# Attention transposes in the mix phase: fp16 split in SBUF and DMA transpose in place of TensorE transposes through PSUM, with re-budgeted SBUF tags and a lagged PV product in the sparse branch

A Trainium2 kernel in Tile, reviewed for correctness before it was run.

## The reference

~~~python
import jax, jax.numpy as jnp
from jax import lax
import numpy as np
D_MODEL = 1024
BATCH = 1
SEQ = 1024
DEPTH = 1
N_META = 16
BLOCK = 128
HEAD_DIM = 64
ROPE_THETA = 10000.0
EPS = 1e-6
NEG_INF = -1e30
SA_HEADS = 8
SA_KV_HEADS = 1
TOPK_MAX = 256
IDX_HEADS = 4
IDX_DIM = 64
SW_HEADS = 8
SW_KV_HEADS = 2
WINDOW = 128
D_FF = 2816
IN_SIZES = (
    SA_HEADS * HEAD_DIM,
    SA_KV_HEADS * HEAD_DIM,
    SA_KV_HEADS * HEAD_DIM,
    IDX_HEADS * IDX_DIM,
    IDX_DIM,
    IDX_HEADS,
    SW_HEADS * HEAD_DIM,
    SW_KV_HEADS * HEAD_DIM,
    SW_KV_HEADS * HEAD_DIM,
    D_MODEL,
    D_MODEL,
)
IN_WIDTH = int(sum(IN_SIZES))
IN_SPLITS = tuple(int(v) for v in np.cumsum(IN_SIZES)[:-1])
kernel_name = "hybrid_dsa_swa_sink_macaron_meta"
def rmsnorm(x, g):
    xf = x.astype(jnp.float32)
    y = xf * lax.rsqrt(jnp.mean(xf * xf, axis=-1, keepdims=True) + EPS)
    return (y * g.astype(jnp.float32)).astype(x.dtype)
def rope(x, pos):
    d = x.shape[-1]
    inv_freq = 1.0 / (ROPE_THETA ** (jnp.arange(0, d, 2, dtype=jnp.float32) / d))
    ang = pos.astype(jnp.float32)[:, None] * inv_freq[None, :]
    cos = jnp.cos(ang)[None, :, None, :].astype(x.dtype)
    sin = jnp.sin(ang)[None, :, None, :].astype(x.dtype)
    x1, x2 = x[..., : d // 2], x[..., d // 2:]
    return jnp.concatenate([x1 * cos - x2 * sin, x2 * cos + x1 * sin], axis=-1)
def swiglu(x, w_gate, w_up, w_down):
    return (jax.nn.silu(x @ w_gate) * (x @ w_up)) @ w_down
def sparse_branch(qa, ka, va, qi, ki, wi, pos, kvalid, topk):
    B, N = qa.shape[0], qa.shape[1]
    NC = N // BLOCK
    scale = HEAD_DIM ** -0.5
    def to_blocks(t):
        return jnp.moveaxis(t.reshape((B, NC, BLOCK) + t.shape[2:]), 1, 0)
    def one_block(args):
        qa_b, qi_b, wi_b, qpos = args
        rel = jax.nn.relu(jnp.einsum('bqhd,bsd->bqhs', qi_b, ki).astype(jnp.float32))
        score = jnp.einsum('bqhs,bqh->bqs', rel, wi_b.astype(jnp.float32))
        admissible = kvalid[None, :] & (pos[None, :] <= qpos[:, None])
        score = jnp.where(admissible[None], score, NEG_INF)
        top_val, top_idx = lax.top_k(score, topk)
        sel_ok = top_val > 0.5 * NEG_INF
        k_sel = jax.vmap(lambda a, i: a[i])(ka, top_idx)
        v_sel = jax.vmap(lambda a, i: a[i])(va, top_idx)
        s = jnp.einsum('bqhd,bqkd->bqhk', qa_b, k_sel).astype(jnp.float32) * scale
        s = jnp.where(sel_ok[:, :, None, :], s, NEG_INF)
        p = jax.nn.softmax(s, axis=-1).astype(va.dtype)
        o = jnp.einsum('bqhk,bqkd->bqhd', p, v_sel)
        return o.reshape(B, BLOCK, SA_HEADS * HEAD_DIM)
    out = lax.map(one_block, (to_blocks(qa), to_blocks(qi), to_blocks(wi), pos.reshape(NC, BLOCK)))
    return jnp.moveaxis(out, 0, 1).reshape(B, N, SA_HEADS * HEAD_DIM)
def swa_branch(qs, ks, vs, sinks, pos, kvalid):
    B, N = qs.shape[0], qs.shape[1]
    NC = N // BLOCK
    G = SW_HEADS // SW_KV_HEADS
    scale = HEAD_DIM ** -0.5
    q = qs.reshape(B, NC, BLOCK, SW_KV_HEADS, G, HEAD_DIM)
    k = ks.reshape(B, NC, BLOCK, SW_KV_HEADS, HEAD_DIM)
    v = vs.reshape(B, NC, BLOCK, SW_KV_HEADS, HEAD_DIM)
    shift = lambda t: jnp.concatenate([jnp.zeros_like(t[:, :1]), t[:, :-1]], axis=1)
    kb = jnp.concatenate([shift(k), k], axis=2)
    vb = jnp.concatenate([shift(v), v], axis=2)
    pos_c = pos.reshape(NC, BLOCK)
    val_c = kvalid.reshape(NC, BLOCK)
    prev_pos = jnp.concatenate([jnp.full((1, BLOCK), -1, pos.dtype), pos_c[:-1]], axis=0)
    prev_val = jnp.concatenate([jnp.zeros((1, BLOCK), bool), val_c[:-1]], axis=0)
    kpos = jnp.concatenate([prev_pos, pos_c], axis=1)
    kval = jnp.concatenate([prev_val, val_c], axis=1)
    diff = pos_c[:, :, None] - kpos[:, None, :]
    mask = kval[:, None, :] & (diff >= 0) & (diff < WINDOW)
    s = jnp.einsum('bcqkgd,bcskd->bckgqs', q, kb).astype(jnp.float32) * scale
    s = jnp.where(mask[None, :, None, None], s, NEG_INF)
    sink = sinks.astype(jnp.float32).reshape(1, 1, SW_KV_HEADS, G, 1, 1)
    m = jnp.maximum(jnp.max(s, axis=-1, keepdims=True), sink)
    e = jnp.exp(s - m)
    p = e / (jnp.sum(e, axis=-1, keepdims=True) + jnp.exp(sink - m))
    o = jnp.einsum('bckgqs,bcskd->bcqkgd', p.astype(vs.dtype), vb)
    return o.reshape(B, N, SW_HEADS * HEAD_DIM)
def setup_inputs(seed: int = 0) -> dict:
    key = jax.random.key(seed)
    ks = jax.random.split(key, 20)
    f32 = jnp.float32
    nrm = lambda k, shape, fan_in: jax.random.normal(k, shape, f32) * (fan_in ** -0.5)
    gain = lambda k, shape: 1.0 + 0.01 * jax.random.normal(k, shape, f32)
    L = DEPTH
    return {
        "x": jax.random.normal(ks[0], (BATCH, SEQ, D_MODEL), f32),
        "meta_tokens": jax.random.normal(ks[1], (N_META, D_MODEL), f32),
        "norm_ffn1": gain(ks[2], (L, D_MODEL)),
        "w_ffn1_gate": nrm(ks[3], (L, D_MODEL, D_FF), D_MODEL),
        "w_ffn1_up": nrm(ks[4], (L, D_MODEL, D_FF), D_MODEL),
        "w_ffn1_down": nrm(ks[5], (L, D_FF, D_MODEL), D_FF),
        "norm_mix": gain(ks[6], (L, D_MODEL)),
        "w_in": nrm(ks[7], (L, D_MODEL, IN_WIDTH), D_MODEL),
        "sinks": 0.5 * jax.random.normal(ks[8], (L, SW_HEADS), f32),
        "w_branch_sparse": nrm(ks[9], (L, SA_HEADS * HEAD_DIM, D_MODEL), SA_HEADS * HEAD_DIM),
        "w_branch_swa": nrm(ks[10], (L, SW_HEADS * HEAD_DIM, D_MODEL), SW_HEADS * HEAD_DIM),
        "w_out": nrm(ks[11], (L, D_MODEL, D_MODEL), D_MODEL),
        "norm_ffn2": gain(ks[12], (L, D_MODEL)),
        "w_ffn2_gate": nrm(ks[13], (L, D_MODEL, D_FF), D_MODEL),
        "w_ffn2_up": nrm(ks[14], (L, D_MODEL, D_FF), D_MODEL),
        "w_ffn2_down": nrm(ks[15], (L, D_FF, D_MODEL), D_FF),
        "norm_final": gain(ks[16], (D_MODEL,)),
    }
def reference(x, meta_tokens, norm_ffn1, w_ffn1_gate, w_ffn1_up, w_ffn1_down, norm_mix, w_in, sinks,
              w_branch_sparse, w_branch_swa, w_out, norm_ffn2, w_ffn2_gate, w_ffn2_up, w_ffn2_down, norm_final):
    B, S, D = x.shape
    topk = min(TOPK_MAX, S // 4)
    n_pad = BLOCK - N_META
    h = jnp.concatenate([
        jnp.zeros((B, n_pad, D), x.dtype),
        jnp.broadcast_to(meta_tokens.astype(x.dtype)[None], (B, N_META, D)),
        x,
    ], axis=1)
    N = h.shape[1]
    pos = jnp.arange(N, dtype=jnp.int32) - n_pad
    kvalid = pos >= 0
    rpos = jnp.maximum(pos, 0)
    idx_scale = (IDX_HEADS ** -0.5) * (IDX_DIM ** -0.5)
    for l in range(DEPTH):
        h = h + 0.5 * swiglu(rmsnorm(h, norm_ffn1[l]), w_ffn1_gate[l], w_ffn1_up[l], w_ffn1_down[l])
        u = rmsnorm(h, norm_mix[l])
        qa, ka, va, qi, ki, wi, qs, ksw, vsw, ga, gb = jnp.split(u @ w_in[l], IN_SPLITS, axis=-1)
        qa = rope(qa.reshape(B, N, SA_HEADS, HEAD_DIM), rpos)
        ka = rope(ka.reshape(B, N, SA_KV_HEADS, HEAD_DIM), rpos)[:, :, 0]
        va = va.reshape(B, N, HEAD_DIM)
        qi = rope(qi.reshape(B, N, IDX_HEADS, IDX_DIM), rpos)
        ki = rope(ki.reshape(B, N, 1, IDX_DIM), rpos)[:, :, 0]
        wi = wi * idx_scale
        qs = rope(qs.reshape(B, N, SW_HEADS, HEAD_DIM), rpos)
        ksw = rope(ksw.reshape(B, N, SW_KV_HEADS, HEAD_DIM), rpos)
        vsw = vsw.reshape(B, N, SW_KV_HEADS, HEAD_DIM)
        o_sparse = sparse_branch(qa, ka, va, qi, ki, wi, pos, kvalid, topk)
        o_swa = swa_branch(qs, ksw, vsw, sinks[l], pos, kvalid)
        merged = (jax.nn.sigmoid(ga) * (o_sparse @ w_branch_sparse[l])
                  + jax.nn.sigmoid(gb) * (o_swa @ w_branch_swa[l]))
        h = h + merged @ w_out[l]
        h = h + 0.5 * swiglu(rmsnorm(h, norm_ffn2[l]), w_ffn2_gate[l], w_ffn2_up[l], w_ffn2_down[l])
    return rmsnorm(h[:, BLOCK:], norm_final)
_drawn_inputs = setup_inputs
def setup_inputs(seed=0):
    import zlib
    import numpy as np
    out = dict(_drawn_inputs(seed))
    spreads = {}
    factors = {'norm_ffn1': 8.0, 'norm_mix': 8.0, 'sinks': 8.0, 'norm_ffn2': 8.0, 'norm_final': 5.712}
    for name, (base, spread) in spreads.items():
        noise = np.random.default_rng([zlib.crc32(name.encode()), seed]).standard_normal(out[name].shape)
        drawn = base * np.exp(spread * noise) if base else spread * noise
        out[name] = __import__('jax').numpy.asarray(drawn.astype(out[name].dtype))
    for name, factor in factors.items():
        out[name] = (out[name] * factor).astype(out[name].dtype)
    return out
~~~

## The kernel before

This version passed the check below.

Parts that the change does not touch are left out, as marked.

~~~python
from contextlib import ExitStack
import numpy as np
import concourse.bass as bass
import concourse.tile as tile
from concourse import mybir
from concourse._compat import with_exitstack
F16 = mybir.dt.float16
F32 = mybir.dt.float32
I32 = mybir.dt.int32
U16 = mybir.dt.uint16
AF = mybir.ActivationFunctionType
ALU = mybir.AluOpType
P = 128
D = 1024
KD = D // P
SEQ = 1024
META = 16
T = META + SEQ
DFF = 2816
NF = DFF // P
NB = SEQ // P
HD = 64
TOPK = 256
NEG = -1e30
MARK = -3e38
EPS = 1e-6
WS = 256.0
HS = 0.25
HW = (528, 512)
HS0 = (0, 528, 1040)
SUB_ALL = (((0, 272), (272, 528)), ((0, 512),))
SUB_TOK = (((0, 512),), ((0, 512),))
F_GROUPS = ((0, 4), (4, 8), (8, 12), (12, 16), (16, 22))
def blocks_of(subs):
    out = []
    for c0, c1 in subs:
        if (c1 - c0) % P:
            out.append((c0, c0 + META))
            c0 += META
        while c0 < c1:
            out.append((c0, c0 + P))
            c0 += P
    return out
@with_exitstack
def layer_kernel(ctx: ExitStack, tc: tile.TileContext, xT, gains, wgu1, wd1, win, wvi, wbs, wbw, wout,
                 wgu2, wd2, sinks, rope, m_swa0, m_swa, m_sp0, eye, out):
    nc = tc.nc
    cst = ctx.enter_context(tc.tile_pool(name="cst", bufs=1))
    big = ctx.enter_context(tc.tile_pool(name="big", bufs=1))
    dram = ctx.enter_context(tc.tile_pool(name="dram", bufs=1, space=bass.MemoryType.DRAM))
    ph = {}
    def open_phase(name):
        ph["stack"] = ExitStack()
        ph["sb"] = ph["stack"].enter_context(tc.tile_pool(name="sb" + name, bufs=1))
        ph["ps"] = ph["stack"].enter_context(
            tc.tile_pool(name="ps" + name, bufs=1, space=bass.MemoryType.PSUM))
        ph["mix"] = name == "mix"
    def close_phase():
        ph["stack"].close()
    def hp(shape, dt, name):
        return big.tile(shape, dt, tag="hp", name=name, bufs=36)
    def ntmp(name):
        return big.tile([P, 528], F32, tag="nt", name=name, bufs=2)
    def tmp(shape, dt, name):
        return ph["sb"].tile(shape, dt, tag="t", name=name, bufs=6)
    def atmp(shape, dt, name):
        return ph["sb"].tile(shape, dt, tag="ta", name=name, bufs=2)
    def mcst(shape, dt, name, bufs=1):
        return ph["sb"].tile(shape, dt, tag=name, name=name, bufs=bufs)
    def mmps(name):
        return ph["ps"].tile([P, 512], F32, tag="mm", name=name, bufs=3)
    def qkps(name):
        return ph["ps"].tile([P, 512], F32, tag="qk", name=name, bufs=2)
    def trps(name):
        if not ph["mix"]:
            return ph["ps"].tile([P, ph["S"], 512], F32, tag="w", name=name, bufs=8 // ph["S"])[:, 0, :]
        return ph["ps"].tile([P, 512], F32, tag="tr", name=name, bufs=2)
    def small(w, name):
        pool = cst if name.startswith("n_") else ph["sb"]
        return pool.tile([P, w], F32, tag=name, name=name, bufs=2)
    def ptile(name):
        return ph["sb"].tile([P, T], F32, tag="P", name=name, bufs=3)
    open_phase("ffn1")
    ph["S"] = 2
    h = [[hp([P, HW[x]], F32, "h") for _ in range(KD)] for x in range(2)]
    def load_h(x):
        for k in range(KD):
            nc.sync.dma_start(h[x][k], xT[k][:, HS0[x]:HS0[x + 1]])
    load_h(0)
    ident = cst.tile([P, P], F32, name="ident")
    nc.sync.dma_start(ident, eye)
    g_all = cst.tile([P, 4, KD], F32, name="g_all")
    nc.sync.dma_start(g_all, gains)
    ones = cst.tile([P, 1], F32, name="ones")
    nc.vector.memset(ones, 1.0)
    def load_raw(src, n):
        st = big.tile([P, 1024], F32, tag="wst", name="wst", bufs=2)
        nc.sync.dma_start(st[:, :n], src)
        return st
    def split_w(sp, st, n):
        nc.scalar.activation(sp[:, 0, :n], st[:, :n], AF.Copy, scale=WS)
        nc.vector.scalar_tensor_tensor(sp[:, 1, :n], st[:, :n], WS, sp[:, 0, :n],
                                       op0=ALU.mult, op1=ALU.subtract)
    def wsp_tile():
        return big.tile([P, 2, 1024], F16, tag="wsp", name="wsp", bufs=4)
    def load_w(src, n, st=None):
        if st is None:
            st = load_raw(src, n)
        sp = wsp_tile()
        split_w(sp, st, n)
        return sp
    def mm3(ps, w, wcols, xt, xcols, start, stop):
        nc.tensor.matmul(ps, w[:, 0, wcols], xt[:, 0, xcols], start=start, stop=False)
        nc.tensor.matmul(ps, w[:, 0, wcols], xt[:, 1, xcols], start=False, stop=False)
        nc.tensor.matmul(ps, w[:, 1, wcols], xt[:, 0, xcols], start=False, stop=stop)
    def proj(ps, w, u, c0, c1):
        nk = len(u)
        for k in range(nk):
            mm3(ps, w, slice(k * P, (k + 1) * P), u[k], slice(c0, c1), k == 0, k == nk - 1)
    def square_into(k, hk, acc):
        w = hk.shape[1]
        if k == 0:
            nc.scalar.activation(acc[:, :w], hk, AF.Square)
# ... lines 124 to 127 left out
    def new_acc():
        return big.tile([P, 528], F32, tag="acc", name="acc", bufs=2)
    def norm_stats(acc, subs):
        bl = blocks_of(subs)
        nb = len(bl)
        ps = trps("nsum")
        for j, (b0, _) in enumerate(bl):
            nc.tensor.matmul(ps[:, j:j + 1], acc[:, b0:b0 + P], ones, start=True, stop=True)
        a = small(8, "n_a")
        nc.vector.tensor_scalar(a[:, :nb], ps[:, :nb], 1.0 / D, EPS, op0=ALU.mult, op1=ALU.add)
# ... lines 138 to 146 left out
    def norm_bcast(r, subs):
        bl = blocks_of(subs)
        res = []
        for s0, s1 in subs:
            ps = trps("nbc")
            for j, (b0, b1) in enumerate(bl):
                if s0 <= b0 < s1:
                    nc.tensor.matmul(ps[:, b0 - s0:b1 - s0], r[:, j:j + 1].to_broadcast([P, P]),
                                     ident[:, :b1 - b0], start=True, stop=True)
            res.append((s0, s1, ps))
        return res
    def fpage(shape, dt, name):
        return ph["sb"].tile(shape, dt, tag="fp", name=name, bufs=22)
    def ftmp(name):
        return ph["sb"].tile([P, 528], F32, tag="ft", name=name, bufs=6)
    def fbtmp(name):
        return ph["sb"].tile([P, 528], F32, tag="fb", name=name, bufs=5)
    def wide(name):
        return ph["ps"].tile([P, ph["S"], 512], F32, tag="w", name=name, bufs=8 // ph["S"])
    def norm_u(r, hs, gi, subs, keep=False, saved=None):
        width = hs[0].shape[1]
        u = [hp([P, 2, width], F16, "u") for _ in range(KD)]
        rb = hp([P, width], F32, "rb") if keep else None
        for s0, s1, ps in norm_bcast(r, subs):
            w = s1 - s0
            for k in (range(KD) if saved is None else (0, 4, 1, 5, 2, 6, 3, 7)):
                if saved is not None and k % 4 < 2:
                    t = saved[k] = ftmp("un")
                else:
                    t = ntmp("un")
                nc.vector.scalar_tensor_tensor(t[:, :w], hs[k][:, s0:s1], g_all[:, gi, k:k + 1], ps[:, :w],
                                               op0=ALU.mult, op1=ALU.mult)
                nc.scalar.activation(u[k][:, 0, s0:s1], t[:, :w], AF.Copy)
                nc.vector.tensor_sub(u[k][:, 1, s0:s1], t[:, :w], u[k][:, 0, s0:s1])
            if keep:
                nc.scalar.activation(rb[:, s0:s1], ps[:, :w], AF.Copy)
        return (u, rb) if keep else u
    def ffn(u, rb, hs, gi, wgu, wd, other_half, passes, saved):
        S = ph["S"]
        wa = hs[0][0].shape[1] // S
        wb = 512 // S
        va = lambda t: t[:, :S * wa].rearrange("p (s w) -> p s w", s=S)
        vb = lambda t: t[:, :512].rearrange("p (s w) -> p s w", s=S)
        def split_x(dst, src):
            nc.scalar.activation(dst[:, 0, :], src, AF.Copy)
            nc.vector.tensor_sub(dst[:, 1, :], src, dst[:, 0, :])
        def new_hid(x):
            made[0] += 1
            return (fpage if made[0] <= 6 else hp)([P, 2, hs[x][0].shape[1]], F16, "hid")
        made = [0]
        def halves_of(x):
            if x == 0:
                return [(s, s * wa, (s + 1) * wa) for s in range(S)]
            return [(0, 0, 512)]
        def plain(ps, w, tiles, x):
            for s, c0, c1 in halves_of(x):
                proj(ps[:, s, :c1 - c0], w, tiles, c0, c1)
        def pview(ps, x):
            return ps[:, :, :wa] if x == 0 else ps[:, 0:1, :512]
# ... lines 206 to 208 left out
        def plain_pair(f):
            ws = [load_w(wgu[2 * f + i], 1024, raws.pop(0) if raws else None) for i in range(4)]
            vals = [None] * 4
            for x in range(2):
                if x == 1:
                    ahead.append(wide_weights(wgu[2 * f + 4], wgu[2 * f + 6]))
                    t_blocks.extend(make_t())
                for i in range(2):
# ... lines 217 to 228 left out
        def combine(a1, b1, a2, b2, t1):
            nc.gpsimd.tensor_sub(vb(t1), vb(b1), va(a1)[:, :, :wb])
            nc.gpsimd.tensor_sub(vb(b1), vb(b2), vb(b1))
            nc.gpsimd.tensor_sub(va(a1)[:, :, :wb], vb(b2), vb(t1))
            nc.gpsimd.tensor_sub(va(a2), va(a2), va(a1))
            return t1, a1, b1, a2
        WT = (512, S * wa, 512, S * wa)
        def make_t():
            res = [[], [], [], []]
            def gained(t, x, k):
                n = hs[x][k].shape[1]
                nc.vector.scalar_tensor_tensor(t[:, :n], hs[x][k], g_all[:, gi, k:k + 1], rb[x],
                                               op0=ALU.mult, op1=ALU.mult)
                return t
            firsts = []
            for i in range(4):
                mk = fpage if i < 3 else hp
                firsts.append([None] * 2 if i > 1 else [gained(mk([P, 528], F32, "tu"), 0, k) for k in (i, i + 4)])
            for i in range(4):
                (a1, a2), (b1, b2) = firsts[i], (saved.get(k) or gained(ftmp("tu"), 1, k) for k in (i, i + 4))
                if a1 is None:
                    a1, a2 = [gained(hp([P, 528], F32, "tu"), 0, k) for k in (i, i + 4)]
                tiles = a1, b1, a2, b2
                for lst, t, n in zip(res, combine(*tiles, ftmp("t1")), WT):
                    dst = fpage([P, 2, n], F16, "tb")
                    split_x(dst, t[:, :n])
                    lst.append(dst)
            return res
        def product(ps, w, off, tiles, stride, n, start, stop):
            nk = len(tiles)
            for k in range(nk):
                wc = slice(off + k * P, off + (k + 1) * P)
                for j, (a, y) in enumerate(((0, 0), (0, 1), (1, 0))):
                    for s in range(S):
                        nc.tensor.matmul(ps[:, s, :n], w[:, a, wc], tiles[k][:, y, s * stride:s * stride + n],
                                         start=start and k == 0 and j == 0, stop=stop and k == nk - 1 and j == 2,
                                         skip_group_check=True)
        def sums(s1, s2, s3, s4, a11, a12, a21, a22):
            nc.vector.tensor_add(s1, a21, a22)
# ... lines 268 to 270 left out
        def wide_weights(src1, src2):
# ... lines 272 to 275 left out
            sa = ph["sb"].tile([P, 1024], F32, tag="wS", name="sa", bufs=2)
            sb = ph["sb"].tile([P, 1024], F32, tag="wS", name="sb", bufs=2)
# ... lines 278 to 281 left out
            x3 = ph["sb"].tile([P, 2, 1024], F16, tag="ws", name="x3", bufs=2)
            split_w(x3, sb, 1024)
            x4 = ph["sb"].tile([P, 2, 512], F16, tag="w4", name="x4", bufs=2)
            split_w(x4, r2[:, hi], 512)
            return (x1, 0), (x1, 512), (x2, 0), (x2, 512), (x3, 0), (x3, 512), (x4, 0)
        def joint_weights(src, hn):
            r = load_raw(src, 4 * hn)
            q = [slice(i * hn, (i + 1) * hn) for i in range(4)]
            sa = ph["sb"].tile([P, 1024], F32, tag="wS", name="sa", bufs=2)
# ... lines 291 to 356 left out
        def up_part(f, blocks, gates):
# ... lines 358 to 361 left out
            return [g[0] for g in gates]
        def add_down(d, x, ps, w, src=None):
            hv = va(hs[0][d])[:, :, :w] if x == 0 else vb(hs[1][d])
            nc.vector.scalar_tensor_tensor(hv, ps, DS, hv, op0=ALU.mult, op1=ALU.add)
        DS = 0.5 / (HS * WS)
# ... lines 367 to 460 left out
    hsp = dram.tile([KD, P, T], F32, name="hspill")
# ... lines 462 to 470 left out
    for lst, i in ((cos, 0), (sin, 1)):
        for x in range(2):
            t = hp([P, HW[x]], F32, "cs")
            nc.sync.dma_start(t, rope[i][:, HS0[x]:HS0[x + 1]])
            lst.append(t)
    msk0 = mcst([P, META + P], F32, "msk0")
    nc.sync.dma_start(msk0, m_swa0)
    msk1 = mcst([P, 2 * P], F32, "msk1")
    nc.sync.dma_start(msk1, m_swa)
    sp0 = mcst([P, META + P], F32, "sp0")
    nc.sync.dma_start(sp0, m_sp0)
    snk = mcst([P, 8], F32, "snk")
    nc.sync.dma_start(snk, sinks.to_broadcast([P, 8]))
    snk8 = mcst([P, 8], F32, "snk8")
    nc.vector.tensor_scalar(snk8, snk, 8.0, None, op0=ALU.mult)
    def rope_split(w1, w2, x, subs):
        ys = [tmp([P, 2, 528], F16, "ry") for _ in range(2)]
        o = subs[0][0]
        for c0, c1 in subs:
# ... lines 490 to 494 left out
            for y, a, b, op in ((ys[0], p1, p2, ALU.subtract), (ys[1], p2, p1, ALU.add)):
# ... lines 496 to 498 left out
                nc.vector.tensor_mul(t2[:, :w], b[:, :w], sin[x][:, c0:c1])
                nc.gpsimd.tensor_tensor(out=t1[:, :w], in0=t1[:, :w], in1=t2[:, :w], op=op)
                nc.scalar.activation(y[:, 0, c0 - o:c1 - o], t1[:, :w], AF.Copy)
                nc.gpsimd.tensor_sub(y[:, 1, c0 - o:c1 - o], t1[:, :w], y[:, 0, c0 - o:c1 - o])
        return ys
    def stack_q(ys, qt):
        scr = dram.tile([2, 2, P, 512], F16, tag="qscr", name="qscr", bufs=3)
        for half in range(2):
            nc.sync.dma_start(scr[:, half].rearrange("l r t -> r l t"), ys[half][:, :, :512])
        rows = scr.rearrange("l h (p j) t -> (l h p) j t", j=4)
        for i in range(2):
            nc.sync.dma_start(qt[i], rows[:, 2 * i:2 * i + 2, :])
    def stack_k(ys, kts, w):
        scr = dram.tile([2, P, 2, w], F16, tag=f"kscr{w}", name="kscr")
        for half in range(2):
            nc.sync.dma_start(scr[half], ys[half][:, :, :w])
        rows = scr.rearrange("h (p j) l t -> (h p) j l t", j=4)
        for j in range(4):
            for dup in range(2):
                nc.sync.dma_start(kts[j][64 * dup:64 * dup + 64, :, :w], rows[:, j])
    def q_half(w1, w2, x):
        qt = [hp([P, 2, 512], F16, "q") for _ in range(2)]
        c0 = META if x == 0 else 0
        stack_q(rope_split(w1, w2, x, ((c0, c0 + 512),)), qt)
        return qt
    kt = [[hp([P, 2, HW[x]], F16, "k") for _ in range(4)] for x in range(2)]
    qi, qs, qa = [], [], []
    VW = 196
    vt = mcst([P, 2, NB + 1, 192], F16, "vt")
    wi = mcst([P, NB, 4], F32, "wi")
    wn = mcst([P, NB, 4], F32, "wn")
    def k_half(x):
        w1, w2 = load_w(win[0], 1024), load_w(win[1], 1024)
        stack_k(rope_split(w1, w2, x, SUB_ALL[x]), kt[x], HW[x])
    def q_groups(xs, first, n):
        res = [[] for _ in xs]
        for g in range(n):
            w1 = load_w(win[first + 2 * g], 1024)
            w2 = load_w(win[first + 2 * g + 1], 1024)
            for lst, x in zip(res, xs):
                lst.append(q_half(w1, w2, x))
        return res
    def v_half(x):
        wv = [load_w(wvi[:, :5 * VW], 5 * VW), load_w(wvi[:, 5 * VW:], 3 * VW)]
        for j in (range(5) if x == 0 else range(5, NB + 1)):
# ... lines 544 to 547 left out
            for k in range(KD):
                w, kk = (wv[0], k) if k < 5 else (wv[1], k - 5)
                for a, b in ((0, 0), (1, 0), (0, 1)):
                    nc.tensor.matmul(ps[:m, :VW], u2[x][k][:, a, c0:c0 + m], w[:, b, kk * VW:(kk + 1) * VW],
                                     start=n == 0, stop=n == 3 * KD - 1)
                    n += 1
            nc.scalar.activation(vt[:m, 0, j, :], ps[:m, :192], AF.Copy, scale=1.0 / WS)
            nc.vector.scalar_tensor_tensor(vt[:m, 1, j, :], ps[:m, :192], 1.0 / WS, vt[:m, 0, j, :],
                                           op0=ALU.mult, op1=ALU.subtract)
            if j:
# ... lines 558 to 563 left out
    def v_meta(col_of):
        vm = mcst([P, 2, 512], F16, "vm")
        nc.gpsimd.memset(vm, 0.0)
        for hh in range(8):
            o = col_of(hh)
            nc.sync.dma_start(vm[16 * hh:16 * hh + 16, :, 64 * hh:64 * hh + 64], vt[0:16, :, 0, o:o + 64])
        return vm
    def pieces(w):
        n = -(-w // 512)
        step = -(-w // (n * 16)) * 16
        return [(c, min(w, c + step)) for c in range(0, w, step)]
    def qk(ps, qs, hh, b, head, c0, c1):
        lhs = qs[b // 4][hh // 4][(hh % 4) // 2][:, hh % 2, (b % 4) * P:(b % 4 + 1) * P]
        for x in range(2):
            s0, s1 = max(c0, HS0[x]), min(c1, HS0[x + 1])
            if s0 < s1:
                for hl in range(2):
                    nc.tensor.matmul(ps[:, s0 - c0:s1 - c0], lhs, kt[x][head][:, hl, s0 - HS0[x]:s1 - HS0[x]],
                                     start=hl == 0, stop=hl == 1)
    KA, KI, KS = 0, 1, 2
    sc = {}
    def score(b):
        w = META + P * (b + 1)
        raw = ph["sb"].tile([P, w], F32, tag=f"sc{b}", name=f"sc{b}")
# ... lines 588 to 615 left out
    def search(bs):
        n = len(bs)
        nm = f"s{bs[0]}"
        def st(name, dt=I32, bufs=1):
            return mcst([P, n], dt, nm + name, bufs)
        thr = st("thr", F32)
        for j, b in enumerate(bs):
            nc.vector.memset(thr[:, j:j + 1], float(2 * TOPK - 1 - META - P * (b + 1)))
        def accept(bias):
            s = st("S", F32, 2)
            for j, b in enumerate(bs):
                w = META + P * (b + 1)
                junk = ph["sb"].tile([P, T], F16, tag="jk", name="jk", bufs=1)
                nc.scalar.activation(junk[:, :w], sc[b][0], AF.Sign, bias=bias[:, j:j + 1],
                                     accum_out=s[:, j:j + 1])
            d = st("d", bufs=2)
            nc.vector.tensor_tensor(out=d, in0=s, in1=thr, op=ALU.is_ge)
            return d
        zero = st("z", F32)
        nc.vector.memset(zero, 0.0)
        d = accept(zero)
        key = st("key")
        nc.vector.tensor_scalar(key, d, 1, 31, op0=ALU.bitwise_xor, op1=ALU.logical_shift_left)
        flip = st("flip")
        nc.vector.tensor_scalar(flip, key, 31, -2 ** 31, op0=ALU.arith_shift_right, op1=ALU.bitwise_or)
        for k in range(30, -1, -1):
            nb = st("nb", bufs=2)
            nc.vector.scalar_tensor_tensor(nb, key, 1 << k, flip, op0=ALU.bitwise_or, op1=ALU.bitwise_xor)
            d = accept(nb.bitcast(F32))
            nc.vector.scalar_tensor_tensor(key, d, k, key, op0=ALU.logical_shift_left, op1=ALU.bitwise_or)
        nc.vector.tensor_scalar(flip, flip, -2 ** 31, None, op0=ALU.bitwise_xor)
        val = st("val")
        nc.vector.tensor_tensor(out=val, in0=key, in1=flip, op=ALU.bitwise_xor)
        cnt = st("cnt", F32)
        for j, b in enumerate(bs):
            w = META + P * (b + 1)
            junk = ph["sb"].tile([P, T], F16, tag="jk", name="jk", bufs=1)
            nc.vector.tensor_scalar(out=junk[:, :w], in0=sc[b][0], scalar1=val.bitcast(F32)[:, j:j + 1],
                                    scalar2=None, op0=ALU.is_gt, op1=ALU.add, accum_out=cnt[:, j:j + 1])
        nc.vector.tensor_scalar(cnt, cnt, float(TOPK), None, op0=ALU.is_ge)
        half = key.bitcast(U16).rearrange("p (n t) -> p n t", t=2)
        low, carry = st("low", F32), st("car", F32)
        nc.vector.tensor_tensor(out=low, in0=half[:, :, 0], in1=cnt, op=ALU.add)
        nc.vector.tensor_scalar(carry, low, 65536.0, None, op0=ALU.is_ge)
        nc.vector.scalar_tensor_tensor(half[:, :, 0], carry, -65536.0, low, op0=ALU.mult, op1=ALU.add)
        nc.vector.tensor_tensor(out=half[:, :, 1], in0=half[:, :, 1], in1=carry, op=ALU.add)
        kth = st("kth")
        nc.vector.tensor_tensor(out=kth, in0=key, in1=flip, op=ALU.bitwise_xor)
        return {b: kth.bitcast(F32)[:, j:j + 1] for j, b in enumerate(bs)}
    def select(b, kth):
        w = META + P * (b + 1)
        raw = sc[b][0]
        gt = ph["sb"].tile([P, T], F16, tag="jk", name="gt", bufs=1)[:, :w]
        eq = ph["sb"].tile([P, T], F16, tag="eq", name="eq", bufs=1)[:, :w]
        room = small(8, "room")[:, 0:1]
        nc.vector.tensor_scalar(out=gt, in0=raw, scalar1=kth, scalar2=None, op0=ALU.is_gt, op1=ALU.add,
                                accum_out=room)
        nc.vector.tensor_scalar(room, room, -1.0, float(TOPK), op0=ALU.mult, op1=ALU.add)
        nc.vector.tensor_scalar(eq, raw, kth, None, op0=ALU.is_equal)
        nc.vector.tensor_tensor_scan(eq, eq, eq, 0.0, op0=ALU.add, op1=ALU.bypass)
        nc.vector.tensor_scalar(eq, eq, room, None, op0=ALU.is_le)
        nc.vector.scalar_tensor_tensor(eq, raw, kth, eq, op0=ALU.is_equal, op1=ALU.mult)
        nc.vector.tensor_add(eq, eq, gt)
        nc.vector.tensor_scalar(raw, eq, -1.0, -NEG, op0=ALU.add, op1=ALU.mult)
    def transposed(srcs, pt, base):
        for i in range(0, len(srcs), 4):
            part = srcs[i:i + 4]
            n = len(part) * P
            ps = trps("ptr")
            for j, s in enumerate(part):
                nc.tensor.transpose(ps[:, j * P:(j + 1) * P], s, ident)
            o = (base + i) * P
            nc.scalar.activation(pt[:, 0, o:o + n], ps[:, :n], AF.Copy)
            nc.vector.tensor_sub(pt[:, 1, o:o + n], ps[:, :n], pt[:, 0, o:o + n])
    def mm_pv(ps, pt, po, v, start, stop=False):
        for n, (a, c) in enumerate(((0, 0), (1, 0), (0, 1))):
            nc.tensor.matmul(ps, pt[:, a, po:po + P], v[c], start=start and n == 0, stop=stop and n == 2,
                             skip_group_check=True)
    def finish(pv, rec, oT, b):
        o = atmp([P, 8, HD], F32, "o")
        nc.vector.tensor_mul(o, pv.rearrange("p (h d) -> p h d", h=8), rec[:, :, None].to_broadcast([P, 8, HD]))
        of = o.rearrange("p h d -> p (h d)")
        ps = trps("otr")
        for c in range(4):
            nc.tensor.transpose(ps[:, c * P:(c + 1) * P], of[:, c * P:(c + 1) * P], ident)
        q0 = (b % 4) * P
        psv = ps.rearrange("p (c q) -> p c q", c=4)
        nc.scalar.activation(oT[:, 0, :, q0:q0 + P], psv, AF.Copy)
        nc.vector.tensor_sub(oT[:, 1, :, q0:q0 + P], psv, oT[:, 0, :, q0:q0 + P])
    def pttile(name):
        return ph["sb"].tile([P, 2, 1024], F16, tag="PT", name=name, bufs=2)
    def swa_block(b, qs, oT):
        c0 = 0 if b == 0 else META + P * (b - 1)
        c1 = META + P * (b + 1)
        w = c1 - c0
        msk = msk0 if b == 0 else msk1
        mx = small(8, "a_mx")
        sm = small(8, "a_sm")
        Ps = [ptile("psw")[:, :1024].rearrange("p (h w) -> p h w", h=4) for _ in range(2)]
        for hp_ in range(4):
            ps = qkps("ps_s")
            for j in range(2):
                hh = 2 * hp_ + j
                qk(ps[:, j * 256:j * 256 + w], qs, hh, b, KS + hh // 4, c0, c1)
            for j in range(2):
                hh = 2 * hp_ + j
                nc.vector.tensor_tensor_reduce(out=Ps[hh // 4][:, hh % 4, :w], in0=ps[:, j * 256:j * 256 + w],
                                               in1=msk, scale=1.0, scalar=snk8[:, hh:hh + 1], op0=ALU.add,
                                               op1=ALU.max, accum_out=mx[:, hh:hh + 1])
        ng = small(8, "a_ng")
        nc.vector.tensor_scalar(ng, mx, -0.125, None, op0=ALU.mult)
        for hh in range(8):
            pp = Ps[hh // 4][:, hh % 4, :w]
            nc.scalar.activation(pp, pp, AF.Exp, bias=ng[:, hh:hh + 1], scale=0.125, accum_out=sm[:, hh:hh + 1])
        es = small(8, "a_es")
        nc.vector.tensor_add(es, snk, ng)
        nc.scalar.activation(es, es, AF.Exp)
        nc.vector.tensor_add(sm, sm, es)
        rec = small(8, "a_rec")
        nc.vector.reciprocal(rec, sm)
        pv = ph["ps"].tile([P, 512], F32, tag="pv", name="pv_s", bufs=1)
        first = True
        for g in range(2):
            pt = pttile("pts")
            tiles = (META,) if b == 0 else (0, P)
            transposed([Ps[g][:, hh, c:c + P] for hh in range(4) for c in tiles], pt, 0)
            nt = len(tiles)
            for hh in range(4):
                hg = 4 * g + hh
                for i in range(nt):
                    kb = 1 if b == 0 else b + i
                    o = 64 + 64 * g
                    mm_pv(pv[:, hg * HD:(hg + 1) * HD], pt, (hh * nt + i) * P,
                          (vt[:, 0, kb, o:o + 64], vt[:, 1, kb, o:o + 64]), first,
                          stop=b > 0 and hg == 7 and i == nt - 1)
                    first = False
        if b == 0:
            pm = mcst([P, 8, META], F32, "pm", 2)
            for g in range(2):
                nc.vector.tensor_copy(pm[:, 4 * g:4 * g + 4, :], Ps[g][:, :, :META])
            meta_pv(pv, pm, v_meta(lambda hh: 64 + 64 * (hh // 4)))
        finish(pv, rec, oT, b)
    def meta_pv(pv, pm, vm):
        pmt = mcst([P, 2, P], F16, "pmt")
        transposed([pm.rearrange("p h m -> p (h m)")], pmt, 0)
        mm_pv(pv, pmt, 0, (vm[:, 0, :], vm[:, 1, :]), False, stop=True)
    def sparse_block(b, qa, oT):
        w = META + P * (b + 1)
        bias = sp0 if b == 0 else sc[b][1]
        mx = small(24, "b_mx")
        sm = small(8, "b_sm")
        ng = small(8, "b_ng")
        pm = mcst([P, 8, META], F32, "pm", 2)
        pv = ph["ps"].tile([P, 512], F32, tag="pv", name="pv_b", bufs=1)
        pc = pieces(w)
        for hh in range(8):
            pp = ptile("psp")
            prev = MARK
            for i, (c0, c1) in enumerate(pc):
                ps = qkps("ps_a")
                qk(ps[:, :c1 - c0], qa, hh, b, KA, c0, c1)
                cur = mx[:, 3 * hh + i:3 * hh + i + 1]
                nc.vector.tensor_tensor_reduce(out=pp[:, c0:c1], in0=ps[:, :c1 - c0], in1=bias[:, c0:c1],
                                               scale=1.0, scalar=prev, op0=ALU.add, op1=ALU.max, accum_out=cur)
                prev = cur
            nc.vector.tensor_scalar(ng[:, hh:hh + 1], prev, -0.125, None, op0=ALU.mult)
            nc.scalar.activation(pp[:, :w], pp[:, :w], AF.Exp, bias=ng[:, hh:hh + 1], scale=0.125,
                                 accum_out=sm[:, hh:hh + 1])
            nc.gpsimd.tensor_copy(pm[:, hh, :], pp[:, :META])
            pt = pttile("ptb")
            transposed([pp[:, META + i * P:META + (i + 1) * P] for i in range(b + 1)], pt, 0)
            for i in range(b + 1):
                mm_pv(pv[:, hh * HD:(hh + 1) * HD], pt, i * P, (vt[:, 0, i + 1, 0:64], vt[:, 1, i + 1, 0:64]),
                      hh == 0 and i == 0)
        meta_pv(pv, pm, vm_sp)
        rec = small(8, "b_rec")
        nc.vector.reciprocal(rec, sm)
        finish(pv, rec, oT, b)
    def new_oT():
        return ph["sb"].tile([P, 2, 4, 512], F16, tag="oT", name="oT", bufs=3)
    def gated(x, gw, bw, oT):
        pg = mmps("p_gate")
        c0 = META if x == 0 else 0
        proj(pg, gw, u2[x], c0, c0 + 512)
        gt = tmp([P, 528], F32, "gt")
        nc.scalar.activation(gt[:, :512], pg, AF.Tanh, scale=0.5 / WS)
        pb = mmps("p_br")
        for c in range(4):
            for n, (a, y) in enumerate(((0, 0), (0, 1), (1, 0))):
                nc.tensor.matmul(pb, bw[:, a, c * P:(c + 1) * P], oT[:, y, c, :],
                                 start=c == 0 and n == 0, stop=c == 3 and n == 2)
        return gt, pb
    oT_w = []
    for x in range(2):
        k_half(x)
        qi += q_groups((x,), 2, 1)
        if x == 0:
            mix_norm(1, norm_stats(acc, SUB_ALL[1]))
        v_half(x)
        for b in range(4 * x, 4 * x + 4):
            if b:
                score(b)
        qs += q_groups((x,), 4, 2)
        oT_w.append(new_oT())
        for b in range(4 * x, 4 * x + 4):
            swa_block(b, qs, oT_w[x])
    qa += q_groups((0, 1), 8, 2)
    vm_sp = v_meta(lambda hh: 0)
    oT_s = [new_oT()]
    kth = search((5, 6, 7))
    merged = [[], []]
    def swa_merge(d):
        gw, bw = load_w(win[12 + d], 1024), load_w(wbw[d], 512)
        for x in range(2):
            mg = hp([P, 512], F32, "mg")
            gt, pb = gated(x, gw, bw, oT_w[x])
            nc.vector.scalar_tensor_tensor(mg, gt[:, :512], 1.0, pb, op0=ALU.add, op1=ALU.mult)
            merged[x].append(mg)
    by_max(1)
    by_max(2)
# ... lines 836 to 844 left out
    by_max(4)
    oT_s.append(new_oT())
    swa_merge(4)
    swa_merge(5)
# ... lines 849 to 858 left out
    def ffn2_norm(x, acc):
        u, rb = norm_u(norm_stats(acc, SUB_TOK[x]), h2[x], 2, SUB_TOK[x], keep=True, saved=saved2 if x else None)
        u3.append(u)
        rb3.append(rb)
    for x in range(2):
        mT = []
        for d in range(KD):
            gw, bw = load_w(win[20 + d], 1024), load_w(wbs[d], 512)
            mt = hp([P, 2, 512], F16, "mt")
            gt, pb = gated(x, gw, bw, oT_s[x])
            nc.vector.scalar_tensor_tensor(gt[:, :512], gt[:, :512], 1.0, pb, op0=ALU.add, op1=ALU.mult)
            nc.vector.tensor_add(gt[:, :512], gt[:, :512], merged[x][d])
            nc.scalar.activation(mt[:, 0, :], gt[:, :512], AF.Copy, scale=0.5 / WS)
            nc.vector.scalar_tensor_tensor(mt[:, 1, :], gt[:, :512], 0.5 / WS, mt[:, 0, :],
                                           op0=ALU.mult, op1=ALU.subtract)
            mT.append(mt)
            if x == 1 and d == 3:
                ffn2_norm(0, acc)
        h2.append([])
        acc = new_acc()
        c0 = META if x == 0 else HS0[1]
        for d in range(KD):
            w = load_w(wout[d], 1024)
            t = tmp([P, 528], F32, "hin")
            nc.sync.dma_start(t[:, :512], hsp[d][:, c0:c0 + 512])
            ps = mmps("p_out")
            proj(ps, w, mT, 0, 512)
            hd = hp([P, 512], F32, "h2")
            nc.vector.scalar_tensor_tensor(hd, ps, 1.0 / WS, t[:, :512], op0=ALU.mult, op1=ALU.add)
            h2[x].append(hd)
            square_into(d, hd, acc)
    close_phase()
    open_phase("ffn2")
    ph["S"] = 1
    def write_out(x, c0, c1, r):
        (s0, s1, ps), = norm_bcast(r, ((c0, c1),))
        w = c1 - c0
        for k in range(KD):
            t = ftmp("yo")
            nc.vector.scalar_tensor_tensor(t[:, :w], h2[x][k][:, c0:c1], g_all[:, 3, k:k + 1], ps[:, :w],
                                           op0=ALU.mult, op1=ALU.mult)
            nc.sync.dma_start(out[k * P:(k + 1) * P, 512 * x + c0:512 * x + c1], t[:, :w])
    def last_pass(x, c0, c1):
        return x, ((c0, c1),), lambda r: write_out(x, c0, c1, r)
# ... lines 903 to 907 left out
def _layout(inputs):
    a = {k: np.ascontiguousarray(v) for k, v in inputs.items()}
    def chunks(w):
        kin, n = w.shape
        return np.ascontiguousarray(w.reshape(kin // P, P, n // P, P).transpose(2, 1, 0, 3)).reshape(
            n // P, P, kin)
# ... lines 914 to 934 left out
    def halves(heads):
        return [np.stack([x[:, 32 * i:32 * i + 32] for x in heads], axis=2).reshape(D, P) for i in range(2)]
    def heads(x, lo, hi):
        return [x[:, HD * i:HD * (i + 1)] for i in range(lo, hi)]
    cols = halves([ka, ki] + heads(ks, 0, 2)) + halves(heads(qi, 0, 4))
    cols += halves(heads(qs, 0, 4)) + halves(heads(qs, 4, 8))
# ... lines 941 to 948 left out
    f32 = np.float32
    e = np.arange(0, HD, 2, dtype=f32) / f32(HD)
    inv = f32(1.0) / np.power(np.float64(10000.0), e.astype(np.float64)).astype(f32)
    ang = (np.arange(T, dtype=f32)[None, :] * inv[:, None]).astype(f32).astype(np.float64)
# ... lines 953 to 963 left out
_ORDER = ["xT", "gains", "wgu1", "wd1", "win", "wvi", "wbs", "wbw", "wout", "wgu2", "wd2", "sinks", "rope",
          "m_swa0", "m_swa", "m_sp0", "eye"]
def kernel(**inputs):
    import concourse.bacc as _bacc
    from concourse.bass_utils import run_bass_kernel_spmd as _run
    nc = _bacc.Bacc("TRN2", target_bir_lowering=False, num_devices=1)
    r = _layout(inputs)
    arrays, args = {}, []
    for name in _ORDER:
        arr = np.ascontiguousarray(r[name])
        arrays[f"in_{name}_dram"] = arr
        args.append(nc.dram_tensor(f"in_{name}_dram", arr.shape, mybir.dt.from_np(arr.dtype),
                                   kind="ExternalInput").ap())
    args.append(nc.dram_tensor("out_0_dram", (D, SEQ), F32, kind="ExternalOutput").ap())
# ... lines 978 to 983 left out
~~~

## The change

The probabilities, the meta columns and the attention outputs are no longer transposed on TensorE in fp32 and split while leaving PSUM. `flip` first splits the source into fp16 high and low parts in SBUF, then one DMA transpose on the sync queue turns all 128-column blocks of both parts. This takes work off TensorE, VectorE and PSUM. In the sparse branch each head's PV product is issued `LAG` heads late, so that TensorE can score the next head while the transpose is in flight. Space for the new `PH` tag comes from dropping `eq` and `pmt` and cutting tag `t` from six to five buffers.

~~~diff
--- before.py
+++ after.py
@@ -29,8 +29,9 @@
 HW = (528, 512)
 HS0 = (0, 528, 1040)
 SUB_ALL = (((0, 272), (272, 528)), ((0, 512),))
 SUB_TOK = (((0, 512),), ((0, 512),))
+LAG = 1
 F_GROUPS = ((0, 4), (4, 8), (8, 12), (12, 16), (16, 22))
 def blocks_of(subs):
     out = []
     for c0, c1 in subs:
@@ -61,9 +62,9 @@
         return big.tile(shape, dt, tag="hp", name=name, bufs=36)
     def ntmp(name):
         return big.tile([P, 528], F32, tag="nt", name=name, bufs=2)
     def tmp(shape, dt, name):
-        return ph["sb"].tile(shape, dt, tag="t", name=name, bufs=6)
+        return ph["sb"].tile(shape, dt, tag="t", name=name, bufs=5)
     def atmp(shape, dt, name):
         return ph["sb"].tile(shape, dt, tag="ta", name=name, bufs=2)
     def mcst(shape, dt, name, bufs=1):
         return ph["sb"].tile(shape, dt, tag=name, name=name, bufs=bufs)
@@ -664,10 +665,10 @@
         return {b: kth.bitcast(F32)[:, j:j + 1] for j, b in enumerate(bs)}
     def select(b, kth):
         w = META + P * (b + 1)
         raw = sc[b][0]
-        gt = ph["sb"].tile([P, T], F16, tag="jk", name="gt", bufs=1)[:, :w]
-        eq = ph["sb"].tile([P, T], F16, tag="eq", name="eq", bufs=1)[:, :w]
+        pair = ph["sb"].tile([P, 2 * T], F16, tag="PH", name="pair", bufs=2)
+        gt, eq = pair[:, :w], pair[:, T:T + w]
         room = small(8, "room")[:, 0:1]
         nc.vector.tensor_scalar(out=gt, in0=raw, scalar1=kth, scalar2=None, op0=ALU.is_gt, op1=ALU.add,
                                 accum_out=room)
         nc.vector.tensor_scalar(room, room, -1.0, float(TOPK), op0=ALU.mult, op1=ALU.add)
@@ -676,35 +677,31 @@
         nc.vector.tensor_scalar(eq, eq, room, None, op0=ALU.is_le)
         nc.vector.scalar_tensor_tensor(eq, raw, kth, eq, op0=ALU.is_equal, op1=ALU.mult)
         nc.vector.tensor_add(eq, eq, gt)
         nc.vector.tensor_scalar(raw, eq, -1.0, -NEG, op0=ALU.add, op1=ALU.mult)
-    def transposed(srcs, pt, base):
-        for i in range(0, len(srcs), 4):
-            part = srcs[i:i + 4]
-            n = len(part) * P
-            ps = trps("ptr")
-            for j, s in enumerate(part):
-                nc.tensor.transpose(ps[:, j * P:(j + 1) * P], s, ident)
-            o = (base + i) * P
-            nc.scalar.activation(pt[:, 0, o:o + n], ps[:, :n], AF.Copy)
-            nc.vector.tensor_sub(pt[:, 1, o:o + n], ps[:, :n], pt[:, 0, o:o + n])
-    def mm_pv(ps, pt, po, v, start, stop=False):
+    def flip(src, n, out=None):
+        sp = ph["sb"].tile([P, 2 * T], F16, tag="PH", name="psplit", bufs=2)
+        shape = src.shape
+        hi, lo = sp[:, :n], sp[:, n:2 * n]
+        if len(shape) == 3:
+            hi, lo = [v.rearrange("p (a b) -> p a b", a=shape[1]) for v in (hi, lo)]
+        nc.scalar.activation(hi, src, AF.Copy)
+        nc.gpsimd.tensor_sub(lo, src, hi)
+        if out is None:
+            pt = ph["sb"].tile([P, 2048], F16, tag="PT", name="ptT", bufs=2)
+            out = pt[:, :2 * n].rearrange("p (c q) -> p c q", q=P)
+        nc.sync.dma_start_transpose(out=out, in_=sp[:, :2 * n])
+        return out
+    def mm_pv(ps, pt, i, v, start, stop=False):
+        nt = pt.shape[1] // 2
         for n, (a, c) in enumerate(((0, 0), (1, 0), (0, 1))):
-            nc.tensor.matmul(ps, pt[:, a, po:po + P], v[c], start=start and n == 0, stop=stop and n == 2,
+            nc.tensor.matmul(ps, pt[:, a * nt + i, :], v[c], start=start and n == 0, stop=stop and n == 2,
                              skip_group_check=True)
     def finish(pv, rec, oT, b):
         o = atmp([P, 8, HD], F32, "o")
         nc.vector.tensor_mul(o, pv.rearrange("p (h d) -> p h d", h=8), rec[:, :, None].to_broadcast([P, 8, HD]))
-        of = o.rearrange("p h d -> p (h d)")
-        ps = trps("otr")
-        for c in range(4):
-            nc.tensor.transpose(ps[:, c * P:(c + 1) * P], of[:, c * P:(c + 1) * P], ident)
         q0 = (b % 4) * P
-        psv = ps.rearrange("p (c q) -> p c q", c=4)
-        nc.scalar.activation(oT[:, 0, :, q0:q0 + P], psv, AF.Copy)
-        nc.vector.tensor_sub(oT[:, 1, :, q0:q0 + P], psv, oT[:, 0, :, q0:q0 + P])
-    def pttile(name):
-        return ph["sb"].tile([P, 2, 1024], F16, tag="PT", name=name, bufs=2)
+        flip(o.rearrange("p h d -> p (h d)"), 512, oT.rearrange("p y c t -> p (y c) t")[:, :, q0:q0 + P])
     def swa_block(b, qs, oT):
         c0 = 0 if b == 0 else META + P * (b - 1)
         c1 = META + P * (b + 1)
         w = c1 - c0
@@ -734,19 +731,17 @@
         rec = small(8, "a_rec")
         nc.vector.reciprocal(rec, sm)
         pv = ph["ps"].tile([P, 512], F32, tag="pv", name="pv_s", bufs=1)
         first = True
+        nt = 1 if b == 0 else 2
+        pts = [flip(Ps[g][:, :, META:w] if b == 0 else Ps[g], 4 * nt * P) for g in range(2)]
         for g in range(2):
-            pt = pttile("pts")
-            tiles = (META,) if b == 0 else (0, P)
-            transposed([Ps[g][:, hh, c:c + P] for hh in range(4) for c in tiles], pt, 0)
-            nt = len(tiles)
             for hh in range(4):
                 hg = 4 * g + hh
                 for i in range(nt):
                     kb = 1 if b == 0 else b + i
                     o = 64 + 64 * g
-                    mm_pv(pv[:, hg * HD:(hg + 1) * HD], pt, (hh * nt + i) * P,
+                    mm_pv(pv[:, hg * HD:(hg + 1) * HD], pts[g], hh * nt + i,
                           (vt[:, 0, kb, o:o + 64], vt[:, 1, kb, o:o + 64]), first,
                           stop=b > 0 and hg == 7 and i == nt - 1)
                     first = False
         if b == 0:
@@ -755,11 +750,9 @@
                 nc.vector.tensor_copy(pm[:, 4 * g:4 * g + 4, :], Ps[g][:, :, :META])
             meta_pv(pv, pm, v_meta(lambda hh: 64 + 64 * (hh // 4)))
         finish(pv, rec, oT, b)
     def meta_pv(pv, pm, vm):
-        pmt = mcst([P, 2, P], F16, "pmt")
-        transposed([pm.rearrange("p h m -> p (h m)")], pmt, 0)
-        mm_pv(pv, pmt, 0, (vm[:, 0, :], vm[:, 1, :]), False, stop=True)
+        mm_pv(pv, flip(pm.rearrange("p h m -> p (h m)"), P), 0, (vm[:, 0, :], vm[:, 1, :]), False, stop=True)
     def sparse_block(b, qa, oT):
         w = META + P * (b + 1)
         bias = sp0 if b == 0 else sc[b][1]
         mx = small(24, "b_mx")
@@ -767,8 +760,13 @@
         ng = small(8, "b_ng")
         pm = mcst([P, 8, META], F32, "pm", 2)
         pv = ph["ps"].tile([P, 512], F32, tag="pv", name="pv_b", bufs=1)
         pc = pieces(w)
+        pts = []
+        def attend(hh):
+            for i in range(b + 1):
+                mm_pv(pv[:, hh * HD:(hh + 1) * HD], pts[hh], i, (vt[:, 0, i + 1, 0:64], vt[:, 1, i + 1, 0:64]),
+                      hh == 0 and i == 0)
         for hh in range(8):
             pp = ptile("psp")
             prev = MARK
             for i, (c0, c1) in enumerate(pc):
@@ -781,13 +779,13 @@
             nc.vector.tensor_scalar(ng[:, hh:hh + 1], prev, -0.125, None, op0=ALU.mult)
             nc.scalar.activation(pp[:, :w], pp[:, :w], AF.Exp, bias=ng[:, hh:hh + 1], scale=0.125,
                                  accum_out=sm[:, hh:hh + 1])
             nc.gpsimd.tensor_copy(pm[:, hh, :], pp[:, :META])
-            pt = pttile("ptb")
-            transposed([pp[:, META + i * P:META + (i + 1) * P] for i in range(b + 1)], pt, 0)
-            for i in range(b + 1):
-                mm_pv(pv[:, hh * HD:(hh + 1) * HD], pt, i * P, (vt[:, 0, i + 1, 0:64], vt[:, 1, i + 1, 0:64]),
-                      hh == 0 and i == 0)
+            pts.append(flip(pp[:, META:w], w - META))
+            if hh >= LAG:
+                attend(hh - LAG)
+        for hh in range(8 - LAG, 8):
+            attend(hh)
         meta_pv(pv, pm, vm_sp)
         rec = small(8, "b_rec")
         nc.vector.reciprocal(rec, sm)
         finish(pv, rec, oT, b)
~~~

## The check

The check is the build for the chip, then a run in the instruction-level simulator with its race detector on. The run must end, and the outputs must be finite and agree with the reference within bounds. The ways it can end:

A. it passes
B. a data race: two accesses to the same memory (SBUF, PSUM or DRAM) that nothing orders, a PSUM bank conflict among them
C. a semaphore race: a wait that different increments can meet, or an increment or clear that is not ordered with a wait and can change what the wait sees
D. deadlock or hang: instructions wait on each other for ever, whether the build finds the cycle, the simulator stops, or the run times out
E. NaN or inf turns up in an output or on the way
F. wrong values: finite, but they differ from the reference by more than the check allows
G. a read of memory that was never written or still holds another tile's data, or an access out of bounds
H. the build refuses the kernel: no space, an operand or instruction that the hardware rules do not allow, or a check of the builder such as low-precision accumulation
I. the chip stops the program with an error

## The review, before the run

**Layout of `flip`.** `sp[:, :n]` holds the high part and `sp[:, n:2 * n]` the low part. The output view is `[P, 2n/128, 128]`, so block `a * nt + i` should be part `a`, key tile `i`. `mm_pv` recovers `nt = pt.shape[1] // 2`.
- SWA, b > 0: `Ps[g]` is [128, 4, 256], n = 1024, and index `hh * 2 + i` is right.
- SWA, b = 0: `META:w` is 16:144, n = 512, and the index is `hh`.
- Sparse: n = 128(b+1), at most 1024. 2n is at most 2048, within both 2T = 2080 and the `PT` width.
- Meta: n = 128 gives two blocks.
- `finish`: `(y c)` gives 8 blocks, high c = 0..3 then low c = 0..3. This matches `oT[:, y, c, :]` in `gated`.

All of this rests on the block-by-block meaning of a 3-D `out` in `dma_start_transpose`, and on a strided output (step 512) being accepted in `finish`. No visible line confirms either.

**Transpose rules.** The Trainium skill's page "DMA: Bandwidth & Descriptors" asks for a hardware-DGE queue, a 2-byte dtype, a partition count in multiples of 16, 32-byte alignment and an SBUF destination. The code uses `nc.sync`, F16, 128 partitions and `q0 * 2` in multiples of 256 bytes. Every visible transpose is on sync, so two transposing streams cannot corrupt each other.

**Ordering.** ScalarE writes `hi`, GpSimd reads it and writes `lo`, the DMA reads both, and TensorE reads `pt`. All are pool tiles, so Tile orders them. GpSimd reads only SBUF (`Ps`, `pp`, `o`, `pm`). The mixed fp32/fp16 subtract is already used in `rope_split`.

**Slots.**
- `PH` (2): every access to `sp` is inside `flip`, and every access to `pair` is inside `select`. No tile waits on later code.
- `PT` (2): SWA holds two. At b = 0 the meta tile comes after both have been consumed. In sparse, `flip` for head 2 follows `attend(0)`, and head 7 follows `attend(5)`. `LAG = 1` is exactly what two slots allow.
- `t` (5): slots go at first write, so the order is t1, t2, y0, t1', t2', y1. The visible temporaries never need more than two `ys` plus a pair. If the hidden lines also evacuated p1 and p2 into `t`, six would be needed. The five hidden lines fit a width, two PSUM tiles and two `proj` calls, so five should do.

**SBUF space.** `PH` adds 2 × 4160 = 8320 bytes per partition. Removed are 2112 (`t`), 2080 (`eq`) and 512 (`pmt`), so the net is +3616.
- `big` is about 109,056 bytes: 36 × 2112 for `hp`, plus `nt`, `wst`, `wsp` and `acc`.
- The visible mix tags come to about 101,150 after the change.
- Constants and small tiles add roughly 2 KB, for about 212.3 KB (decimal).
- The skill's page "SBUF — State Buffer" gives about 208 KiB = 212,992 bytes usable.

This is very tight, and the tiles of `by_max` are hidden. Without the cut of `t` it would overflow, which suggests that the cut was sized to fit.

**PSUM.** `pv` still gets one `start`, from `hh == 0 and i == 0`, and `attend` runs 0 to 7 in order. `meta_pv` closes the group. Fewer `tr` tiles are in use.

**Uninitialised reads.** Only `sp[:, :2 * n]` is transposed, and both halves are fully written. For b = 0 the unwritten columns past 144 are not read. In `select`, `pair[:, T:T + w]` ends at 2080 or less.

**Numerics.** The fp32 values are split as before, only before the transpose instead of after it. The three-term product is unchanged.

**Names.** `flip` inside `search` is a local and does not clash with the function. No visible caller of `transposed` or `pttile` is left.

Least trust: the `dma_start_transpose` call with its 3-D and strided outputs, then the SBUF total.

A 0.69, B 0.03, C 0.01, D 0.04, E 0.01, F 0.07, G 0.03, H 0.11, I 0.01

Forecast: A

## The result

The version passed the check. It also gave the right result on a Trainium2 chip.

## An earlier try

An earlier version of this change was refused by the build:

~~~text
ValueError: Not enough space for pool "sbmix" with 116.21875 kb per partition, max_allocated=0 in MemoryType.SB. There was 100.4375 kb per partition left
  Pool allocated at kernel.py:55
  line 977, in kernel: layer_kernel(tc, *args)
~~~

From that version to this one:

~~~diff
--- before.py
+++ after.py
@@ -24,19 +24,19 @@
 NEG = -1e30
 MARK = -3e38
 EPS = 1e-6
 WS = 256.0
 HS = 0.25
 HW = (528, 512)
 HS0 = (0, 528, 1040)
 SUB_ALL = (((0, 272), (272, 528)), ((0, 512),))
 SUB_TOK = (((0, 512),), ((0, 512),))
-LAG = 2
+LAG = 1
 F_GROUPS = ((0, 4), (4, 8), (8, 12), (12, 16), (16, 22))
 def blocks_of(subs):
     out = []
     for c0, c1 in subs:
         if (c1 - c0) % P:
             out.append((c0, c0 + META))
             c0 += META
         while c0 < c1:
             out.append((c0, c0 + P))
@@ -57,19 +57,19 @@
             tc.tile_pool(name="ps" + name, bufs=1, space=bass.MemoryType.PSUM))
         ph["mix"] = name == "mix"
     def close_phase():
         ph["stack"].close()
     def hp(shape, dt, name):
         return big.tile(shape, dt, tag="hp", name=name, bufs=36)
     def ntmp(name):
         return big.tile([P, 528], F32, tag="nt", name=name, bufs=2)
     def tmp(shape, dt, name):
-        return ph["sb"].tile(shape, dt, tag="t", name=name, bufs=6)
+        return ph["sb"].tile(shape, dt, tag="t", name=name, bufs=5)
     def atmp(shape, dt, name):
         return ph["sb"].tile(shape, dt, tag="ta", name=name, bufs=2)
     def mcst(shape, dt, name, bufs=1):
         return ph["sb"].tile(shape, dt, tag=name, name=name, bufs=bufs)
     def mmps(name):
         return ph["ps"].tile([P, 512], F32, tag="mm", name=name, bufs=3)
     def qkps(name):
         return ph["ps"].tile([P, 512], F32, tag="qk", name=name, bufs=2)
     def trps(name):
@@ -660,40 +660,40 @@
         nc.vector.tensor_scalar(carry, low, 65536.0, None, op0=ALU.is_ge)
         nc.vector.scalar_tensor_tensor(half[:, :, 0], carry, -65536.0, low, op0=ALU.mult, op1=ALU.add)
         nc.vector.tensor_tensor(out=half[:, :, 1], in0=half[:, :, 1], in1=carry, op=ALU.add)
         kth = st("kth")
         nc.vector.tensor_tensor(out=kth, in0=key, in1=flip, op=ALU.bitwise_xor)
         return {b: kth.bitcast(F32)[:, j:j + 1] for j, b in enumerate(bs)}
     def select(b, kth):
         w = META + P * (b + 1)
         raw = sc[b][0]
-        gt = ph["sb"].tile([P, T], F16, tag="jk", name="gt", bufs=1)[:, :w]
-        eq = ph["sb"].tile([P, T], F16, tag="eq", name="eq", bufs=1)[:, :w]
+        pair = ph["sb"].tile([P, 2 * T], F16, tag="PH", name="pair", bufs=2)
+        gt, eq = pair[:, :w], pair[:, T:T + w]
         room = small(8, "room")[:, 0:1]
         nc.vector.tensor_scalar(out=gt, in0=raw, scalar1=kth, scalar2=None, op0=ALU.is_gt, op1=ALU.add,
                                 accum_out=room)
         nc.vector.tensor_scalar(room, room, -1.0, float(TOPK), op0=ALU.mult, op1=ALU.add)
         nc.vector.tensor_scalar(eq, raw, kth, None, op0=ALU.is_equal)
         nc.vector.tensor_tensor_scan(eq, eq, eq, 0.0, op0=ALU.add, op1=ALU.bypass)
         nc.vector.tensor_scalar(eq, eq, room, None, op0=ALU.is_le)
         nc.vector.scalar_tensor_tensor(eq, raw, kth, eq, op0=ALU.is_equal, op1=ALU.mult)
         nc.vector.tensor_add(eq, eq, gt)
         nc.vector.tensor_scalar(raw, eq, -1.0, -NEG, op0=ALU.add, op1=ALU.mult)
     def flip(src, n, out=None):
-        sp = ph["sb"].tile([P, 2048], F16, tag="PH", name="psplit", bufs=3)
+        sp = ph["sb"].tile([P, 2 * T], F16, tag="PH", name="psplit", bufs=2)
         shape = src.shape
         hi, lo = sp[:, :n], sp[:, n:2 * n]
         if len(shape) == 3:
             hi, lo = [v.rearrange("p (a b) -> p a b", a=shape[1]) for v in (hi, lo)]
         nc.scalar.activation(hi, src, AF.Copy)
         nc.gpsimd.tensor_sub(lo, src, hi)
         if out is None:
-            pt = ph["sb"].tile([P, 2048], F16, tag="PT", name="ptT", bufs=4)
+            pt = ph["sb"].tile([P, 2048], F16, tag="PT", name="ptT", bufs=2)
             out = pt[:, :2 * n].rearrange("p (c q) -> p c q", q=P)
         nc.sync.dma_start_transpose(out=out, in_=sp[:, :2 * n])
         return out
     def mm_pv(ps, pt, i, v, start, stop=False):
         nt = pt.shape[1] // 2
         for n, (a, c) in enumerate(((0, 0), (1, 0), (0, 1))):
             nc.tensor.matmul(ps, pt[:, a * nt + i, :], v[c], start=start and n == 0, stop=stop and n == 2,
                              skip_group_check=True)
     def finish(pv, rec, oT, b):
~~~

## Which parts matter

Each of these was run through the same check:

- the change without its part at lines 65 to 669 (from `return ph["sb"].tile(shape, dt, tag="t", name=name, bufs=6)`) of the kernel before: was refused by the build ("ValueError: Not enough space for pool "sbmix" with 104.34375 kb per partition, max_allocated=0 in MemoryType.SB. There was 100.4375 kb per partition left /   Pool allocated at kernel.py:55 /   line 977, in kernel: layer_kernel(tc, *args)")

## Why

**SBUF space decides.** The build left 100.4375 kb per partition for pool "sbmix". The earlier try needed 116.21875 kb. From there to this version the tags shrink as follows:
- `t` from six to five buffers of 2112 bytes: 2.0625 kb.
- `eq` removed: 2.03125 kb.
- `PH` from three of 4096 bytes to two of 4160: 3.875 kb.
- `PT` from four to two buffers of 4096 bytes: 8 kb.

The sum is 15.96875 kb, which puts this version at 100.25 kb, or 192 bytes inside the limit. The run with lines 65 to 669 left as before confirms the `PH` and `PT` terms. Like the earlier try it keeps the sixth `t` buffer and the `eq` tag, and 116.21875 - 3.875 - 8 = 104.34375 kb, exactly what the build refused. The `t` and `eq` terms cancel in that comparison and rest on the declared shapes.

By the same sum, keeping only the sixth `t` buffer would need 102.3125 kb, and keeping only `eq` would need 102.28125 kb. Keeping `pmt` (512 bytes) would need 100.75 kb. Each would be refused (not run).

**Sharing `PH`.** `pair` puts `gt` at `pair[:, :w]` and `eq` at `pair[:, T:T + w]`. For b = 7, w is 1040, so `eq` ends at 2080. The earlier width of 2048 is too small for that slice, so `pair` needs `2 * T`; `flip` fills at most 2048 elements of its tile. Each tile is used only inside `flip` or `select`, so no holder waits on later code.

**Slots of `PT`.** With `LAG = 1` the code issues `flip` for head hh and then `attend(hh - 1)`. The flip of head hh + 1 reuses the slot of head hh - 1, whose last reader is already earlier in the code. At b = 0 the meta flip of `swa_block` comes after the matmuls over both `pts`. In `sparse_block` it comes after `attend(7)`. A lag of 2 with two slots was not run. `attend(0)` would then follow the flip of head 2 in code, but does not read it, so nothing shown tells whether the build would refuse or merely lose the lag.

**Block order.** `flip` lays high and low parts side by side, so block `a * nt + i` is part `a`, tile `i`, and `mm_pv` reads that block with `nt = pt.shape[1] // 2`. In `finish`, the view `"p y c t -> p (y c) t"` walks high then low, as `oT[:, y, c, :]` expects. Reading block `2 * i + a` instead would, where `nt` is above 1, give finite wrong values (not run). The correct outputs show that the 3-D and strided outputs of `dma_start_transpose` behave as the code uses them.

**Engine and memory.** The low part is now made by `nc.gpsimd.tensor_sub(lo, src, hi)`. This is allowed because every `src` is in SBUF: `Ps`, `pp`, `pm`, and `o`, which VectorE fills from `pv`. Passing `pv` itself would put PSUM under GpSimd, which the Trainium skill's page "PSUM — Partial Sum Buffer" rules out.

**Ordering.** ScalarE, GpSimd, the transposing DMA and TensorE meet only through pool tiles, so Tile places the waits, and the race detector found nothing.

**Not settled.** The runs do not show whether five `t` buffers cost time, whether the change is faster, or how the hidden lines use `t`. They show only that the kernel builds, ends and agrees.

## On a chip

A Trainium2 run of this version gave the right result, so the chip question is answered for that run. The silent corruption of two transposing streams in flight together, which the review considered, needs a second stream; in the code shown, every DMA transpose goes through `nc.sync`, which is one stream.

## The review in hindsight

The forecast was right. The deciding step was the SBUF budget: it listed `PH` as added, `t`, `eq` and `pmt` as removed, and got a net of +3616 bytes, which is what the declared shapes give. It also said that without the cut of `t` the pool would overflow, and the arithmetic on the tool's figures agrees.

Its absolute total was softer. It put the visible mix tags at about 101,150 bytes, while the tool's figures, less the declared `t` and `eq` sizes, give 102,656 (100.25 kb) for the whole pool, which also holds the small tiles that the review counted separately and any tiles in lines left out. By that sum the margin was 192 bytes, smaller than its total suggested, and calling the total "very tight" was the sound reading.

One claim went further than the evidence. "`LAG = 1` is exactly what two slots allow" was stated as a hard limit, but `attend(0)` does not depend on a later flip, so a larger lag might only have been held back. Nothing shown tests it. That `LAG = 1` itself is safe was worked out correctly from the code order.

Naming the 3-D and strided `dma_start_transpose` outputs as the least trusted place was reasonable, since no visible line settled them. The run did.

## What to carry to other kernels

When a change trades one path for another that needs new SBUF buffers, add up every tag added and removed, with its count and padded size, against the space left for the pool. Here the margin was 192 bytes by that sum, and leaving the reductions of `t` and `eq` undone was refused by the build. When two kinds of tile share a tag, check the largest slice of each against its declared width. For a delayed consumer, check that the last reader of the slot being reused stands earlier in the code than the new writer.
